# A change to a kernel

A Trainium2 kernel in raw Bass. Each change is traced through the code before it is run; then its result is given, and at the end why.

## The inputs

From the reference program:

~~~python
D_MODEL = 1024
BATCH = 1
SEQ = 256
DEPTH = 1
CHUNK = 64
ATTN_HEADS = 8
ATTN_KV_HEADS = 2
HEAD_DIM = 64
ATTN_WIDTH = ATTN_HEADS * HEAD_DIM
KV_WIDTH = ATTN_KV_HEADS * HEAD_DIM
ATTN_SCALE = HEAD_DIM ** -0.5
IDX_HEADS = 4
IDX_DIM = 64
IDX_ROPE_DIM = 32
IDX_SCALE = (IDX_HEADS ** -0.5) * (IDX_DIM ** -0.5)
IDX_TOPK_MAX = 256
QUERY_BLOCK = 128
POOL_GROUPS = 4
POOL_WINDOWS = (2, 4, 8, 16)
POOL_WIDTH = 512
POOL_GROUP_DIM = POOL_WIDTH // POOL_GROUPS
N_EXPERTS = 32
TOP_K = 4
EXPERT_DIM = D_MODEL
SWIGLU_ALPHA = 1.702
SWIGLU_LIMIT = 7.0
EXPERT_BLOCK = 256
ROPE_THETA = 10000.0
NORM_EPS = 1e-6
IN_SPLITS = (ATTN_WIDTH, KV_WIDTH, KV_WIDTH, IDX_HEADS * IDX_DIM, IDX_DIM, IDX_HEADS, POOL_WIDTH, D_MODEL, D_MODEL)
IN_WIDTH = ATTN_WIDTH + 2 * KV_WIDTH + IDX_HEADS * IDX_DIM + IDX_DIM + IDX_HEADS + POOL_WIDTH + 2 * D_MODEL
kernel_name = "hybrid_dsa_pool_moe_block"
_drawn_inputs = setup_inputs
def setup_inputs(seed: int = 0) -> dict:
    key = jax.random.key(seed)
    ks = jax.random.split(key, 24)
    L = DEPTH
    def normal(k, shape, scale):
        return jax.random.normal(k, shape, jnp.float32) * scale
    x = normal(ks[0], (BATCH, SEQ, D_MODEL), 1.0)
    offsets = jax.random.randint(ks[1], (BATCH, 1), 0, 16, dtype=jnp.int32) * CHUNK
    positions = jnp.arange(SEQ, dtype=jnp.int32)[None, :] + offsets
    return {
        "x": x,
        "positions": positions,
        "norm1_g": 1.0 + normal(ks[2], (L, D_MODEL), 0.05),
        "w_in": normal(ks[3], (L, D_MODEL, IN_WIDTH), D_MODEL ** -0.5),
        "q_norm_g": 1.0 + normal(ks[4], (L, HEAD_DIM), 0.05),
        "k_norm_g": 1.0 + normal(ks[5], (L, HEAD_DIM), 0.05),
        "idx_k_norm_g": 1.0 + normal(ks[6], (L, IDX_DIM), 0.05),
        "idx_k_norm_b": normal(ks[7], (L, IDX_DIM), 0.05),
        "w_branch_attn": normal(ks[8], (L, ATTN_WIDTH, D_MODEL), ATTN_WIDTH ** -0.5),
        "pool_mix_w": normal(ks[9], (L, POOL_GROUPS, POOL_GROUP_DIM, POOL_GROUP_DIM), POOL_GROUP_DIM ** -0.5),
        "pool_scale": 1.0 + normal(ks[10], (L, POOL_WIDTH), 0.05),
        "w_branch_pool": normal(ks[11], (L, POOL_WIDTH, D_MODEL), POOL_WIDTH ** -0.5),
        "w_out": normal(ks[12], (L, D_MODEL, D_MODEL), D_MODEL ** -0.5),
        "norm2_g": 1.0 + normal(ks[13], (L, D_MODEL), 0.05),
        "router_w": normal(ks[14], (L, D_MODEL, N_EXPERTS), D_MODEL ** -0.5),
        "router_b": normal(ks[15], (L, N_EXPERTS), 0.01),
        "w_gate_up": normal(ks[16], (L, N_EXPERTS, D_MODEL, 2 * EXPERT_DIM), D_MODEL ** -0.5),
        "b_gate_up": normal(ks[17], (L, N_EXPERTS, 2 * EXPERT_DIM), 0.02),
        "w_down": normal(ks[18], (L, N_EXPERTS, EXPERT_DIM, D_MODEL), EXPERT_DIM ** -0.5),
        "b_down": normal(ks[19], (L, N_EXPERTS, D_MODEL), 0.02),
    }
def setup_inputs(seed=0):
    import zlib
    import numpy as np
    out = dict(_drawn_inputs(seed))
    spreads = {}
    factors = {'q_norm_g': 2.762, 'b_gate_up': 5.549, 'b_down': 6.459}
    for name, (base, spread) in spreads.items():
        noise = np.random.default_rng([zlib.crc32(name.encode()), seed]).standard_normal(out[name].shape)
        drawn = base * np.exp(spread * noise) if base else spread * noise
        out[name] = __import__('jax').numpy.asarray(drawn.astype(out[name].dtype))
    for name, factor in factors.items():
        out[name] = (out[name] * factor).astype(out[name].dtype)
    return out
~~~

## The kernel

This version passes the check below. Parts that the changes do not touch are left out, as marked.

~~~python
import concourse.bass as bass
from concourse import mybir
from contextlib import ExitStack
P = 128
SEQ = 256
D = 1024
NB = SEQ // P
KC = D // P
HEADS, KV, HD = 8, 2, 64
IH, ID, IROPE = 4, 64, 32
CHUNK = 64
N_SEL = 64
GROUPS, PW = 4, 512
WINDOWS = (2, 4, 8, 16)
E, TOPK = 32, 4
T = 64
PAIRS = E // 2
BANK = 512
C_Q, C_K, C_QI, C_KI, C_POOL, C_GA, C_GP = 0, 512, 768, 1024, 1092, 1604, 2628
IN_W = 3652
EPS = 1e-6
SCALE = HD ** -0.5
IDX_SCALE = (IH ** -0.5) * (ID ** -0.5)
ALPHA, LIMIT = 1.702, 7.0
K_IDENT, K_TRI, K_ONES, K_IOTA, K_INVF = 0, 128, 256, 384, 448
K_W = 480
R_QG, R_KG, R_IG, R_IB, R_RB = 0, 64, 128, 192, 256
R_W = 288
P_G1, P_PS, P_G2 = 0, 8, 12
P_W = 20
SLOTS = 12
PRE_UNITS = 24
PAIR_UNITS = 24
UW = 2048
NEG_MASK = -3.0e38
REPL = -3.4e38
PAD = -3.39e38
BIG_RANK = 1.0e6
TWO_PI = 6.283185307179586
MAGIC = 12582912.0
def two_pi_parts():
    import numpy as np
    c1 = 6.28125
    c2 = float(np.float32(np.floor((TWO_PI - c1) * 2.0 ** 21) / 2.0 ** 21))
    c3 = float(np.float32(TWO_PI - c1 - c2))
    return c1, c2, c3
def block_kernel(nc, x_d, pos_d, w_in, w_a, w_b, w_out, mix_d, router_d, w_gu, w_dn, b_dn,
                 consts_d, bands_d, rows_d, cols_d, bgu_d, out_d):
    f32, i32 = mybir.dt.float32, mybir.dt.int32
    ALU = mybir.AluOpType
    ACT = mybir.ActivationFunctionType
    AX = mybir.AxisListType.X
    ctx = ExitStack()
    with ctx:
        def sb(name, width, dt=f32, parts=P):
            return ctx.enter_context(nc.sbuf_tensor(name, [parts, width], dt))
        def sem(name):
            return ctx.enter_context(nc.semaphore(name))
        def v3(ap, a):
            return ap.rearrange("p (a n) -> p a n", a=a)
        def v4(ap, a, b):
            return ap.rearrange("p (a b n) -> p a b n", a=a, b=b)
        ring = [sb(f"ring{s}", UW) for s in range(SLOTS)]
        consts = sb("consts", K_W)
        rows = sb("rows", R_W)
        cols = sb("cols", P_W)
        bgu_t = sb("bgu", E * KC * 2)
        small = sb("small", 256)
        x_t = sb("x", NB * D)
        xn_t = sb("xn", NB * D)
        hT_t = sb("hT", KC * SEQ)
# ... lines 72 to 82 left out
        rt_t = sb("rt", 2 * NB * SEQ)
        attnT_t = sb("attnT", 4 * SEQ)
        big = sb("big", 6144)
# ... lines 86 to 98 left out
        hT = v3(hT_t[:, :], KC)
# ... lines 100 to 112 left out
        PT = [big[:, 1024:2048].rearrange("p (k h q) -> p k h q", k=1, h=HEADS),
# ... lines 114 to 121 left out
        gu_sb = big[:, 2048:3072]
# ... lines 123 to 132 left out
        rw = v3(pool_t[:, 0:KC * E], KC)
        bank = [ctx.enter_context(nc.psum_tensor(f"bank{j}", [P, BANK], f32)) for j in range(8)]
        PAIR_BANKS = [(0, 1), (2, 3), (4, 5)]
        TB = [bank[6], bank[7]]
        unit_in = [sem(f"unit_in{s}") for s in range(SLOTS)]
        unit_used = [sem(f"unit_used{s}") for s in range(SLOTS)]
        x_in = [sem("x_in0"), sem("x_in1")]
        ident_in, cols_in, small_in, late_in = sem("ident_in"), sem("cols_in"), sem("small_in"), sem("late_in")
        rw_in, bd_in = sem("rw_in"), sem("bd_in")
        act_step, dve_step = sem("act_step"), sem("dve_step")
        xn_ready = sem("xn_ready")
        t_ready = sem("t_ready")
        t_read = [sem("t_read0"), sem("t_read1")]
        job_ready, job_read = sem("job_ready"), sem("job_read")
        gate_out = sem("gate_out")
        ms_ready, root_ready = sem("ms_ready"), sem("root_ready")
        trig_arg, trig_ready = sem("trig_arg"), sem("trig_ready")
        roped = sem("roped")
        relu_ready, relu_used = sem("relu_ready"), sem("relu_used")
        mixedT_ready = sem("mixedT_ready")
        att_masked, att_exp, prob_ready = sem("att_masked"), sem("att_exp"), sem("prob_ready")
        merged_ready, x2_ready, h2_ready = sem("merged_ready"), sem("x2_ready"), sem("h2_ready")
        lg_ready, ex_ready, gates_ready = sem("lg_ready"), sem("ex_ready"), sem("gates_ready")
        n_ready = sem("n_ready")
        out_done = sem("out_done")
        sel_ready, selg_ready, rank_down = sem("sel_ready"), sem("selg_ready"), sem("rank_down")
        gu_done = [sem("guA_done"), sem("guB_done")]
        gu_copied = [sem("guA_copied"), sem("guB_copied")]
        biased, clipped = sem("biased"), sem("clipped")
        sig_ready, act_ready = sem("sig_ready"), sem("act_ready")
        up_ready, prod_ready = sem("up_ready"), sem("prod_ready")
        down_done = sem("down_done")
        d_copied = [sem("d_copied0"), sem("d_copied1")]
        JOBS = ["TA0", "TA1", "S0", "S1", "G0", "G1", "TB0", "TB1", "X0", "X1", "Y0", "Y1", "Y2", "Y3"]
        done = {j: sem(f"{j}_done") for j in JOBS}
        read = {j: sem(f"{j}_read") for j in JOBS}
        groups = [(C_K, 512), (C_KI, 68), (C_Q, 512), (C_POOL, 512),
                  (C_GA, 512), (C_GA + 512, 512), (C_GP, 512), (C_GP + 512, 512)]
        def pre_unit_src(u):
            if u < 16:
                c0, n = groups[u // 2]
                k0 = 4 * (u % 2)
                return w_in[k0 * P:(k0 + 4) * P, c0:c0 + n].rearrange("(k p) n -> p k n", p=P), n * 4
            w, r0 = [(w_a, 16), (w_b, 18), (w_out, 20)][0 if u < 18 else 1 if u < 20 else 2]
            r = (u - r0) * 2 * P
            return w[r:r + 2 * P, :].rearrange("(k p) n -> p k n", p=P), 2 * D
        def pair_unit_src(p, u):
            if u < 16:
                row = (2 * p + u // 8) * D + (u % 8) * P
                return w_gu[bass.ds(row, P), :]
            j = u - 16
            row = (2 * p + j % 2) * D + (j // 2) * 2 * P
            return w_dn[bass.ds(row, 2 * P), :].rearrange("(k p) n -> p k n", p=P)
        (TJ_X, TJ_K, TJ_QI, TJ_KI, TJ_L0, TJ_L1, TJ_Q, TJ_MIX, TJ_POOL, TJ_S0, TJ_S1,
         TJ_P0, TJ_P1, TJ_O, TJ_M, TJ_H2, TJ_R, TJ_RANK, TJ_G) = (
            0, 4, 5, 6, 7, 9, 11, 25, 29, 13, 15, 19, 21, 27, 31, 35, 39, 40, 41)
        BJ_WA, BJ_WB, BJ_WO, BJ_BD = 8, 10, 12, 14
        def short_read(eng, n):
            eng.wait_ge(t_read[0], (n + 1) // 2)
            eng.wait_ge(t_read[1], n // 2)
        block = ctx.enter_context(nc.Block())
        @block.sync
        def _(sp):
            for b in range(NB):
                sp.dma_start(x[:, b, :], x_d[b * P:(b + 1) * P, :]).then_inc(x_in[b], 16)
            def pre_unit(u):
                s = u % SLOTS
                if u >= SLOTS:
                    sp.wait_ge(unit_used[s], u // SLOTS)
                src, w = pre_unit_src(u)
                k = 4 if u < 16 else 2
                sp.dma_start(v3(ring[s][:, 0:w], k), src).then_inc(unit_in[s], 16)
            def pair_unit(p, u, uses):
                s = u % SLOTS
                sp.wait_ge(unit_used[s], uses)
                dst = ring[s][:, :] if u < 16 else v3(ring[s][:, :], 2)
                sp.dma_start(dst, pair_unit_src(p, u)).then_inc(unit_in[s], 16)
            for u in range(PRE_UNITS):
                pre_unit(u)
            for u in range(SLOTS):
                pair_unit(0, u, PRE_UNITS // SLOTS)
            sp.wait_ge(n_ready, 1)
            n = sp.value_load(n_t[0:1, 0:1], min_val=PAIRS, max_val=4 * PAIRS)
            with sp.Fori(0, n - 1) as it:
                here = sp.snap(it % PAIRS)
                after = sp.snap((it + 1) % PAIRS)
                uses1 = sp.snap(2 * it + 3)
                uses2 = sp.snap(2 * it + 4)
                for u in range(SLOTS, PAIR_UNITS):
                    pair_unit(here, u, uses1)
                for u in range(SLOTS):
                    pair_unit(after, u, uses2)
            last_uses = sp.snap(2 * n + 1)
            for u in range(SLOTS, PAIR_UNITS):
                pair_unit(PAIRS - 1, u, last_uses)
            credit = sp.snap(n + 1)
            for j in range(4):
                b, h = j // 2, j % 2
                sp.wait_ge(read[f"Y{j}"], credit)
                sp.dma_start(out_d[b * P:(b + 1) * P, 512 * h:512 * h + 512], x[:, b, 512 * h:512 * h + 512]).then_inc(out_done, 16)
            sp.wait_ge(out_done, 64)
        @block.gpsimd
        def _(pool_e):
            pool_e.dma_start(consts[:, P:K_W], consts_d[:, P:K_W]).then_inc(small_in, 16)
            pool_e.dma_start(rows[:, :], rows_d.to_broadcast([P, R_W])).then_inc(small_in, 16)
            pool_e.dma_start(posi[:, :], pos_d).then_inc(small_in, 16)
            pool_e.dma_start(bands_t, bands_d).then_inc(late_in, 16)
            pool_e.dma_start(mixw, mix_d.rearrange("g c d -> c g d")).then_inc(late_in, 16)
            pool_e.dma_start(bgu_t[:, :], bgu_d).then_inc(late_in, 16)
            pool_e.wait_ge(t_ready, TJ_Q + 2)
            pool_e.dma_start(q_t[0:E, :], b_dn).then_inc(bd_in, 16)
            pool_e.wait_ge(t_ready, TJ_MIX + 2)
            pool_e.dma_start(rw, router_d.rearrange("(k p) e -> p k e", p=P)).then_inc(rw_in, 16)
        @block.scalar
        def _(act):
            steps = [0]
            def step(ins):
                steps[0] += 1
                ins.then_inc(act_step, 1)
                act.wait_ge(act_step, steps[0])
            def evac(dst, src, s):
                return nc.scalar.activation(dst, src, ACT.Copy).then_inc(s, 1)
            def root(col, n, which):
                act.wait_ge(ms_ready, which)
                nc.scalar.activation(small[:, col:col + n], small[:, col:col + n], ACT.Sqrt).then_inc(root_ready, 1)
            for j in JOBS:
                if j.startswith("Y"):
                    act.sem_inc(read[j], 1)
            for s in (*gu_copied, *d_copied, act_ready):
                act.sem_inc(s, 1)
            act.dma_start(ident, consts_d[:, 0:P]).then_inc(ident_in, 16)
            act.dma_start(cols[:, :], cols_d).then_inc(cols_in, 16)
            for b in range(NB):
                act.wait_ge(x_in[b], 16)
                nc.scalar.activation(xn[:, b, :], x[:, b, :], ACT.Square, accum_out=small[:, 128 + b:129 + b]).then_inc(xn_ready, 1)
# ... lines 268 to 272 left out
            def job(j, dst):
                for b in range(NB):
                    act.wait_ge(job_ready, 2 * j + b + 1)
                    n = groups[j][1]
                    src = bank[PAIR_BANKS[j % 3][b]][:, 0:n]
                    nc.scalar.activation(dst[:, b, :], src, ACT.Copy, scale=small[:, 128 + b:129 + b]).then_inc(job_read, 1)
            def gate_job(j, dst, half):
                for b in range(NB):
                    act.wait_ge(job_ready, 2 * j + b + 1)
                    src = bank[PAIR_BANKS[j % 3][b]][:, :]
                    nc.scalar.activation(dst[:, b, half * 512:half * 512 + 512], src, ACT.Sigmoid,
                                         scale=small[:, 128 + b:129 + b]).then_inc(job_read, 1)
            def tcopy(j, dst, n=BANK, func=ACT.Copy):
                act.wait_ge(t_ready, j + 1)
                src = TB[j % 2][:, 0:n]
                if len(dst.shape) == 3:
                    src = v3(src, dst.shape[1])
                if len(dst.shape) == 4:
                    src = v4(src, dst.shape[1], dst.shape[2])
                nc.scalar.activation(dst, src, func).then_inc(t_read[j % 2], 1)
# ... lines 293 to 333 left out
            for b in range(NB):
                nc.scalar.activation(xn[:, b, :], x[:, b, :], ACT.Copy, scale=small[:, 128 + b:129 + b]).then_inc(xn_ready, 1)
            act.wait_ge(lg_ready, 1)
            for b in range(NB):
                nc.scalar.activation(rt_t[:, 128 + 32 * b:160 + 32 * b], rt_t[:, 40 * b:40 * b + E], ACT.Exp,
                                     bias=small[:, 190 + b:191 + b]).then_inc(ex_ready, 1)
            act.wait_ge(t_ready, TJ_G + 1)
            nc.scalar.activation(rt_t[0:E, 256:256 + SEQ], TB[TJ_G % 2][0:E, 0:SEQ], ACT.Copy).then_inc(t_read[TJ_G % 2], 1)
            def take(j, dst, src, count):
                act.wait_ge(done[j], count)
                nc.scalar.activation(dst, src, ACT.Copy).then_inc(read[j], 1)
            def take_gather(count):
                for h in range(2):
                    take(f"G{h}", xg[:, h * 512:h * 512 + 512], TB[h][:, :], count)
            take_gather(1)
            act.wait_ge(n_ready, 1)
            n = act.value_load(n_t[0:1, 0:1], min_val=PAIRS, max_val=4 * PAIRS)
            with act.Fori(0, n) as it:
                c1 = act.snap(it + 1)
                c2 = act.snap(it + 2)
                c21 = act.snap(2 * it + 1)
                c22 = act.snap(2 * it + 2)
                def copy_gu(e, done_count):
                    act.wait_ge(gu_done[e], done_count)
                    for h in range(2):
                        ins = nc.scalar.activation(gu_sb[:, h * 512:h * 512 + 512], bank[2 * e + h][:, :], ACT.Copy)
                    ins.then_inc(gu_copied[e], 1)
                def sigmoid(count):
                    act.wait_ge(clipped, count)
                    nc.scalar.activation(sg, gu1[:, :, 0, :], ACT.Sigmoid, scale=ALPHA).then_inc(sig_ready, 1)
                copy_gu(0, c1)
                for h in range(2):
                    take(f"S{h}", selgT[:, h * P:h * P + P], TB[h][:, 0:P], c1)
                sigmoid(c21)
                copy_gu(1, c1)
                take_gather(c2)
                sigmoid(c22)
                act.wait_ge(down_done, c1)
                nc.scalar.activation(dsb[:, 0:512], bank[4][:, :], ACT.Copy).then_inc(d_copied[0], 1)
        @block.vector
        def _(dve):
            steps = [0]
            def step(ins):
                steps[0] += 1
                ins.then_inc(dve_step, 1)
                dve.wait_ge(dve_step, steps[0])
            V = nc.vector
            rdy = [0]
            def root_and_reciprocal(col, n, scale, which):
                V.tensor_scalar(small[:, col:col + n], small[:, col:col + n], scale, EPS, ALU.mult, ALU.add).then_inc(ms_ready, 1)
                dve.wait_ge(root_ready, 2 * which - 1)
                V.reciprocal(small[:, col:col + n], small[:, col:col + n]).then_inc(root_ready, 1)
                dve.wait_ge(root_ready, 2 * which)
            def gained(j, c0, b, gain):
                dve.wait_ge(t_ready, j + 1)
                g = cols[:, gain + c0:gain + c0 + 4].unsqueeze(2).to_broadcast([P, 4, P])
                V.tensor_tensor(hT[:, c0:c0 + 4, b * P:b * P + P], v3(TB[j % 2][:, :], 4), g, ALU.mult).then_inc(t_read[j % 2], 1)
            dve.wait_ge(cols_in, 16)
            for j in range(4):
                gained(TJ_X + j, 4 * (j % 2), j // 2, P_G1)
            dve.wait_ge(xn_ready, NB)
            root_and_reciprocal(128, 2, 1.0 / D, 1)
            dve.wait_ge(small_in, 48)
            posf = small[:, 188:190]
# ... lines 398 to 406 left out
            step(V.scalar_tensor_tensor(out=angs[4], in0=angs[0], scalar=-1.0, in1=angs[0], op0=ALU.mult, op1=ALU.max))
            V.tensor_scalar(angs[3], angs[4], -1.0, TWO_PI / 4, ALU.mult, ALU.add).then_inc(trig_arg, 1)
            cos = v3(cos_t, NB)
            sin = v3(sin_t, NB)
            def rope(src, outs, nh, half, stride):
                cb = cos[:, :, ::stride].unsqueeze(2).to_broadcast([P, NB, nh, half])
                sb_ = sin[:, :, ::stride].unsqueeze(2).to_broadcast([P, NB, nh, half])
# ... lines 414 to 423 left out
            def head_squares(src, nh, col):
                sq = big[:, 1024:1024 + NB * nh * HD].rearrange("p (b h n) -> p b h n", b=NB, h=nh)
                step(V.tensor_tensor(sq, src, src, ALU.mult))
                step(V.tensor_reduce(out=small[:, col:col + NB * nh], in_=big[:, 1024:1024 + NB * nh * HD].rearrange("p (a n) -> p a n", n=HD),
                                     op=ALU.add, axis=AX))
            def scaled(src, nh, col, gain):
                r = small[:, col:col + NB * nh].rearrange("p (b h) -> p b h", b=NB).unsqueeze(3).to_broadcast([P, NB, nh, HD])
                g = gain.unsqueeze(1).unsqueeze(1).to_broadcast([P, NB, nh, HD])
                step(V.tensor_tensor(src, src, r, ALU.mult))
                step(V.tensor_tensor(src, src, g, ALU.mult))
# ... lines 434 to 509 left out
            def tcopy(j, dst):
                dve.wait_ge(t_ready, j + 1)
                V.tensor_copy(dst, v3(TB[j % 2][:, :], 4)).then_inc(t_read[j % 2], 1)
# ... lines 513 to 521 left out
            def gated(j0, b, gate):
                j = j0 + b
                for h in range(2):
                    dve.wait_ge(job_ready, 2 * j + 1 + h)
                    V.tensor_tensor(gate[:, b, 512 * h:512 * h + 512], bank[PAIR_BANKS[j % 3][h]][:, :],
                                    gate[:, b, 512 * h:512 * h + 512], ALU.mult).then_inc(job_read, 1)
            for b in range(NB):
                gated(BJ_WA, b, siga)
            for b in range(NB):
                gated(BJ_WB, b, sigp)
                dve.wait_ge(job_read, 2 * (BJ_WB + b) + 2)
                V.tensor_tensor(siga[:, b, :], siga[:, b, :], sigp[:, b, :], ALU.add).then_inc(merged_ready, 1)
            for j in (1, 3):
                tcopy(TJ_M + j, hT[:, 4:8, (j // 2) * P:(j // 2) * P + P])
            for b in range(NB):
                j = BJ_WO + b
                for h in range(2):
                    dve.wait_ge(job_ready, 2 * j + 1 + h)
                    V.tensor_tensor(x[:, b, 512 * h:512 * h + 512], bank[PAIR_BANKS[j % 3][h]][:, :],
                                    x[:, b, 512 * h:512 * h + 512], ALU.add).then_inc(job_read, 1)
                dve.wait_ge(job_read, 2 * j + 2)
                dve.sem_inc(x2_ready, 1)
                if b == 0:
                    for g in range(2):
                        gained(TJ_H2 + g, 4 * g, 0, P_G2)
            for g in range(2):
                gained(TJ_H2 + 2 + g, 4 * g, 1, P_G2)
            dve.wait_ge(xn_ready, 2 * NB)
            root_and_reciprocal(128, 2, 1.0 / D, 4)
            lgp = v3(rt_t[:, 0:80], NB)
            rex = v3(rt_t[:, 128:192], NB)
            rwork = v3(rt_t[:, 192:256 + 16], NB)
            rwork = v3(rt_t[:, 512:592], NB)
            msk = v3(rt_t[:, 640:704], NB)
            gex = v3(rt_t[:, 704:768], NB)
            step(V.memset(lgp[:, :, E:E + 8], PAD))
            dve.wait_ge(t_ready, TJ_R + 1)
            lgs = v3(TB[TJ_R % 2][:, 0:SEQ], NB)[:, :, 0:E]
            for b in range(NB):
                ins = V.scalar_tensor_tensor(out=lgp[:, b, 0:E], in0=lgs[:, b, :], scalar=small[:, 128 + b:129 + b],
                                             in1=rows[:, R_RB:R_RB + E], op0=ALU.mult, op1=ALU.add)
            ins.then_inc(t_read[TJ_R % 2], 1)
            dve.wait_ge(t_read[TJ_R % 2], TJ_R // 2 + 1)
            tops = small[:, 204:220]
            for b in range(NB):
                step(V.max(out=tops[:, 8 * b:8 * b + 8], in_=lgp[:, b, 0:E]))
                step(V.memset(tops[:, 8 * b + TOPK:8 * b + 8], PAD))
            V.tensor_scalar(small[:, 190:192], v3(tops, NB)[:, :, 0], -1.0, None, ALU.mult).then_inc(lg_ready, 1)
            for b in range(NB):
                step(V.match_replace(out=rwork[:, b, :], in_to_replace=tops[:, 8 * b:8 * b + 8], in_values=lgp[:, b, :], imm_value=REPL))
            step(V.tensor_scalar(msk, rwork[:, :, 0:E], -3.395e38, None, ALU.is_lt))
            dve.wait_ge(ex_ready, 2)
# ... lines 574 to 578 left out
            step(V.tensor_scalar(notm, msk, -BIG_RANK, BIG_RANK, ALU.mult, ALU.add))
            dve.wait_ge(t_ready, TJ_RANK + 1)
            ranks = v3(TB[TJ_RANK % 2][:, 0:SEQ], NB)[:, :, 0:E]
            step(V.tensor_tensor(rank, ranks, notm, ALU.add))
# ... lines 583 to 585 left out
            for r in (2, 3):
                step(V.scalar_tensor_tensor(out=small[:, 223:224], in0=cnt, scalar=float(r * T), in1=small[:, 223:224], op0=ALU.is_gt, op1=ALU.add))
            V.tensor_scalar(n_t[:, :], small[:, 223:224], float(PAIRS), float(PAIRS), ALU.mult, ALU.add).then_inc(n_ready, 1)
            dve.wait_ge(n_ready, 1)
            dve.sem_inc(t_read[TJ_RANK % 2], 1)
            iota4 = iota.unsqueeze(1).unsqueeze(1).to_broadcast([P, NB, 2, T])
            def make_sel(p):
                r = rank[:, :, bass.ds(2 * p, 2)].unsqueeze(3).to_broadcast([P, NB, 2, T])
                V.tensor_tensor(sel, iota4, r, ALU.is_equal).then_inc(sel_ready, 1)
            def take_xgT(count):
                for h in range(2):
                    dve.wait_ge(done[f"X{h}"], count)
                    g = cols[:, P_G2 + 4 * h:P_G2 + 4 * h + 4].unsqueeze(2).to_broadcast([P, 4, P])
                    V.tensor_tensor(xgT[:, 4 * h:4 * h + 4, :], v3(TB[h][:, :], 4), g, ALU.mult).then_inc(read[f"X{h}"], 1)
            make_sel(0)
            for b in range(NB):
                j = BJ_BD + b
                dve.wait_ge(job_ready, 2 * j + 2)
                for h in range(2):
                    V.tensor_tensor(x[:, b, 512 * h:512 * h + 512], bank[PAIR_BANKS[j % 3][h]][:, :],
                                    x[:, b, 512 * h:512 * h + 512], ALU.add).then_inc(job_read, 1)
            dve.wait_ge(job_read, 2 * (BJ_BD + 2))
            take_xgT(1)
            n = dve.value_load(n_t[0:1, 0:1], min_val=PAIRS, max_val=4 * PAIRS)
            with dve.Fori(0, n) as it:
# ... lines 611 to 614 left out
                dve.wait_ge(sel_ready, c1)
                dve.wait_ge(read["Y3"], c1)
                g = gat[:, :, bass.ds(2 * here, 2)].unsqueeze(3).to_broadcast([P, NB, 2, T])
                V.tensor_tensor(selg, sel, g, ALU.mult).then_inc(selg_ready, 1)
# ... lines 619 to 621 left out
                dve.wait_ge(rank_down, c1)
                dve.wait_ge(done["G1"], c1)
                make_sel(after)
                def swiglu(e):
                    name = "AB"[e]
                    cnt = dve.snap(2 * it + 1 + e)
                    if e == 1:
                        dve.wait_ge(act_ready, dve.snap(2 * it + 2))
                    for h in range(2):
                        j = f"T{name}{h}"
                        dve.wait_ge(done[j], c1)
                        bias = bgu[:, bass.ds(2 * here + e, 1), 4 * h:4 * h + 4, :].rearrange("p e c g -> p (e c) g")
                        V.tensor_tensor(gu1[:, 4 * h:4 * h + 4, :, :], v4(TB[h][:, :], 4, 2),
                                        bias.unsqueeze(3).to_broadcast([P, 4, 2, T]), ALU.add).then_inc(read[j], 1)
                    for h in range(2):
                        dve.wait_ge(read[f"T{name}{h}"], c1)
                    V.tensor_scalar(gu1[:, :, 0, :], gu1[:, :, 0, :], LIMIT, None, ALU.min).then_inc(clipped, 1)
                    V.tensor_scalar(up1, gu1[:, :, 1, :], LIMIT, -LIMIT, ALU.min, ALU.max).then_inc(up_ready, 1)
                    dve.wait_ge(clipped, cnt)
                    dve.wait_ge(up_ready, cnt)
                    V.scalar_tensor_tensor(out=up1, in0=up1, scalar=1.0, in1=gu1[:, :, 0, :],
                                           op0=ALU.add, op1=ALU.mult).then_inc(prod_ready, 1)
                    dve.wait_ge(prod_ready, cnt)
                    dve.wait_ge(sig_ready, cnt)
                    V.tensor_tensor(actT[:, :, T * e:T * e + T], up1, sg, ALU.mult).then_inc(act_ready, 1)
                swiglu(0)
                swiglu(1)
                take_xgT(c2)
                dve.wait_ge(down_done, c1)
                V.tensor_copy(dsb[:, 512:1024], bank[5][:, :]).then_inc(d_copied[1], 1)
                for j in range(4):
                    b, h = j // 2, j % 2
# ... lines 654 to 657 left out
        def _(pe):
            MM = nc.tensor.matmul
            tj = [0]
            def t_job(j):
                assert j == tj[0], (j, tj[0])
                tj[0] += 1
                if j >= 2:
                    pe.wait_ge(t_read[j % 2], j // 2)
                return TB[j % 2]
            def transposes(j, srcs):
                dst = t_job(j)
                for k, s in enumerate(srcs):
                    ins = nc.tensor.transpose(dst[:, k * P:k * P + P], s, ident)
                ins.then_inc(t_ready, 1)
            def unit(u):
                s = u % SLOTS
                pe.wait_ge(unit_in[s], 16 * (u // SLOTS + 1))
                return ring[s]
            def free_unit(u, ins):
                ins.then_inc(unit_used[u % SLOTS], 1)
            def free_banks(j):
                if j >= 3:
                    pe.wait_ge(job_read, 2 * (j - 2))
# ... lines 681 to 698 left out
            def branch(b, j0, u0, nk, lhs, between=None):
                j = j0 + b
                free_banks(j)
                for k in range(nk):
                    if between is not None and k == nk // 2:
                        between()
                    u = u0 + k // 2
                    w = v3(unit(u)[:, :], 2)
                    for h in range(2):
                        ins = MM(bank[PAIR_BANKS[j % 3][h]][:, :], lhs[:, k, b * P:b * P + P], w[:, k % 2, 512 * h:512 * h + 512],
                                 start=k == 0, stop=k == nk - 1)
                        if k == nk - 1:
                            ins.then_inc(job_ready, 1)
                    if b == NB - 1 and k % 2 == 1 and k < nk - 1:
                        free_unit(u, ins)
                if b == NB - 1:
                    pe.wait_ge(job_ready, 2 * (j0 + NB))
                    pe.sem_inc(unit_used[(u0 + nk // 2 - 1) % SLOTS], 1)
            pe.wait_ge(ident_in, 16)
            for b in range(NB):
                pe.wait_ge(x_in[b], 16)
                for g in range(2):
                    transposes(TJ_X + 2 * b + g, [x[:, b, (4 * g + k) * P:(4 * g + k + 1) * P] for k in range(4)])
            short_read(pe, TJ_X + 4)
            for j in range(4):
# ... lines 724 to 730 left out
            for b in range(NB):
                nk = P * (b + 1)
                for par in range(2):
                    dst = t_job((TJ_L0, TJ_L1)[b] + par)
                    for i in range(2):
                        h = 2 * i + par
                        r = 64 * (h % 2)
                        ins = MM(dst[:, i * nk:i * nk + nk], qiT[r:r + 64, h // 2, b * P:b * P + P], kiT_t[r:r + 64, 0:nk],
                                 start=True, stop=True)
                    ins.then_inc(t_ready, 1)
            projection(4)
            pe.wait_ge(roped, 4)
# ... lines 743 to 776 left out
            for b in range(NB):
                dst = t_job(TJ_O + b)
                for kv in range(KV):
                    for par in range(2):
                        for kb in range(b + 1):
                            h0 = 4 * kv + par
                            ins = MM(dst[64 * par:64 * par + 64, kv * 2 * P:(kv + 1) * 2 * P],
                                     kvqi[:, kb, P + 64 * kv:P + 64 * kv + 64], PT[b][:, kb, h0:h0 + 3:2, :],
                                     start=kb == 0, stop=kb == b)
                ins.then_inc(t_ready, 1)
            for j in range(2):
                dst = t_job(TJ_POOL + j)
                for i in range(2):
                    g = 2 * j + i
                    ins = MM(dst[:, i * SEQ:(i + 1) * SEQ], mixw[:, g, :], mixedT[:, g, :], start=True, stop=True)
                ins.then_inc(t_ready, 1)
            for b in range(NB):
                branch(b, BJ_WA, 16, 4, attnT)
# ... lines 795 to 797 left out
            def turn_merged(b):
                pe.wait_ge(merged_ready, b + 1)
                for g in range(2):
                    transposes(TJ_M + 2 * b + g, [siga[:, b, (4 * g + k) * P:(4 * g + k + 1) * P] for k in range(4)])
            def turn_x2(b):
                pe.wait_ge(x2_ready, b + 1)
                for g in range(2):
                    transposes(TJ_H2 + 2 * b + g, [x[:, b, (4 * g + k) * P:(4 * g + k + 1) * P] for k in range(4)])
            turn_merged(0)
            short_read(pe, TJ_M + 2)
            branch(0, BJ_WO, 20, 8, hT, lambda: turn_merged(1))
            short_read(pe, TJ_M + 4)
            branch(1, BJ_WO, 20, 8, hT, lambda: turn_x2(0))
            turn_x2(1)
            pe.wait_ge(rw_in, 16)
            dst = t_job(TJ_R)
            short_read(pe, TJ_H2 + 4)
            for b in range(NB):
                for k in range(KC):
                    ins = MM(dst[:, b * P:b * P + E], hT[:, k, b * P:b * P + P], rw[:, k, :], start=k == 0, stop=k == KC - 1)
            ins.then_inc(t_ready, 1)
            pe.wait_ge(gates_ready, 1)
            dst = t_job(TJ_RANK)
            msk = v3(rt_t[:, 640:704], NB)
            MM(dst[:, 0:E], tri, msk[:, 0, :], start=True, stop=True)
            MM(dst[:, P:P + E], ones, msk[:, 0, :], start=True, stop=False)
            MM(dst[:, P:P + E], tri, msk[:, 1, :], start=False, stop=True)
            MM(dst[:, SEQ:SEQ + E], ones, msk[:, 0, :], start=True, stop=False)
            MM(dst[:, SEQ:SEQ + E], ones, msk[:, 1, :], start=False, stop=True).then_inc(t_ready, 1)
            dst = t_job(TJ_G)
            for b in range(NB):
                ins = MM(dst[0:E, b * P:b * P + P], gat[:, b, :], ident, start=True, stop=True)
            ins.then_inc(t_ready, 1)
            pe.wait_ge(bd_in, 16)
            short_read(pe, TJ_G + 1)
            pe.wait_ge(xn_ready, 3 * NB)
            def gather(count):
                pe.wait_ge(sel_ready, count)
                for h in range(2):
                    for b in range(NB):
                        ins = MM(TB[h][:, :], selb[:, b * P:b * P + P], xn[:, b, 512 * h:512 * h + 512], start=b == 0, stop=b == NB - 1)
                    ins.then_inc(done[f"G{h}"], 1)
            def turn(name, src, h):
                for k in range(4):
                    c = 4 * h + k
                    ins = nc.tensor.transpose(TB[h][:, k * P:k * P + P], src[:, c * P:c * P + P], ident)
                ins.then_inc(done[f"{name}{h}"], 1)
            gather(1)
            for b in range(NB):
                j = BJ_BD + b
                free_banks(j)
                for h in range(2):
                    MM(bank[PAIR_BANKS[j % 3][h]][:, :], rt_t[0:E, 256 + b * P:256 + b * P + P], bd_sb[:, 512 * h:512 * h + 512],
                       start=True, stop=True).then_inc(job_ready, 1)
            for h in range(2):
                pe.wait_ge(read["G0"], 1)
                pe.wait_ge(read["G1"], 1)
                turn("X", xg, h)
            pe.wait_ge(job_read, 2 * (BJ_BD + 2))
            n = pe.value_load(n_t[0:1, 0:1], min_val=PAIRS, max_val=4 * PAIRS)
            with pe.Fori(0, n) as it:
                c1 = pe.snap(it + 1)
                c2 = pe.snap(it + 2)
                a3 = pe.snap(2 * it + 3)
                in1 = pe.snap(32 * it + 48)
                in2 = pe.snap(32 * it + 64)
                def gate_up(e, k):
                    u = 8 * e + k
                    s = u % SLOTS
                    pe.wait_ge(unit_in[s], in1 if u < SLOTS else in2)
                    for h in range(2):
                        for g in range(2):
                            ins = MM(bank[2 * e + h][T * g:T * g + T, :], xgT[:, k, T * e:T * e + T],
                                     ring[s][:, D * g + 512 * h:D * g + 512 * h + 512], start=k == 0, stop=k == KC - 1)
                    ins.then_inc(unit_used[s], 1)
                pe.wait_ge(read["X0"], c1)
                pe.wait_ge(read["X1"], c1)
                pe.wait_ge(gu_copied[0], c1)
                for k in range(KC):
                    gate_up(0, k)
                pe.wait_ge(unit_used[7], pe.snap(2 * it + 3))
                pe.sem_inc(gu_done[0], 1)
                pe.wait_ge(gu_copied[1], c1)
                for k in range(2):
                    gate_up(1, k)
                pe.wait_ge(gu_copied[0], c2)
                pe.wait_ge(read["Y2"], c1)
                turn("TA", gu_sb, 0)
                pe.wait_ge(read["Y3"], c1)
                turn("TA", gu_sb, 1)
                pe.wait_ge(selg_ready, c1)
                for b in range(NB):
                    pe.wait_ge(read[f"TA{b}"], c1)
                    nc.tensor.transpose(TB[b][:, 0:P], selgb[:, b * P:b * P + P], ident).then_inc(done[f"S{b}"], 1)
                for k in range(2, KC):
                    gate_up(1, k)
                pe.wait_ge(unit_used[3], pe.snap(2 * it + 4))
                pe.sem_inc(gu_done[1], 1)
                pe.wait_ge(read["S0"], c1)
                pe.wait_ge(read["S1"], c1)
                gather(c2)
                pe.wait_ge(gu_copied[1], c2)
                for h in range(2):
                    pe.wait_ge(read[f"G{h}"], c2)
                    turn("TB", gu_sb, h)
                for h in range(2):
                    pe.wait_ge(read[f"TB{h}"], c1)
                    turn("X", xg, h)
                pe.wait_ge(act_ready, a3)
                pe.wait_ge(d_copied[0], c1)
                pe.wait_ge(d_copied[1], c1)
                for k2 in range(KC // 2):
                    ws = []
                    for e in range(2):
                        u = 16 + 2 * k2 + e
                        pe.wait_ge(unit_in[u % SLOTS], in2)
                        ws.append(v3(ring[u % SLOTS][:, :], 2))
                    for k in range(2):
                        c = 2 * k2 + k
                        for h in range(2):
                            for e in range(2):
                                ins = MM(bank[4 + h][T * e:T * e + T, :], actT[:, c, T * e:T * e + T],
                                         ws[e][:, k, 512 * h:512 * h + 512], start=c == 0, stop=c == KC - 1)
                                if k == 1 and h == 1:
                                    ins.then_inc(unit_used[(16 + 2 * k2 + e) % SLOTS], 1)
                pe.wait_ge(unit_used[SLOTS - 1], pe.snap(2 * it + 4))
                pe.sem_inc(down_done, 1)
                pe.wait_ge(d_copied[0], c2)
                pe.wait_ge(d_copied[1], c2)
                for j in range(4):
                    b, h = j // 2, j % 2
                    if b == 0:
                        pe.wait_ge(read[f"X{h}"], c2)
                    else:
                        pe.wait_ge(read[f"Y{h}"], c2)
                    MM(TB[h][:, :], selgT[:, b * P:b * P + P], dsb[:, 512 * h:512 * h + 512],
                       start=True, stop=True).then_inc(done[f"Y{j}"], 1)
def constant_tables():
    import numpy as np
# ... lines 937 to 950 left out
def kernel(**inputs):
# ... lines 952 to 957 left out
    rows = np.concatenate([a[k].reshape(-1) for k in ("q_norm_g", "k_norm_g", "idx_k_norm_g", "idx_k_norm_b", "router_b")])
# ... lines 959 to 971 left out
    args = [nc.dram_tensor(k, v.shape, mb.dt.from_np(v.dtype), kind="ExternalInput").ap() for k, v in arrays.items()]
    out = nc.dram_tensor("out_dram", (SEQ, D), mb.dt.float32, kind="ExternalOutput").ap()
# ... lines 974 to 977 left out
~~~

## The check

Each version is built for the chip and then run in the instruction-level simulator with its race detector on. The run must end, and the outputs must be finite and agree with the reference within bounds. A version can fail by a data race, a semaphore race, a deadlock, NaN or inf, wrong values, a read of memory that it has not written, or a refusal by the build. The simulator fills memory that was never written with NaN and refuses most reads of bytes that still belong to an earlier tile.

## Change 1, to the kernel above

~~~diff
--- before.py
+++ after.py
@@ -139,26 +139,26 @@
         x_in = [sem("x_in0"), sem("x_in1")]
         ident_in, cols_in, small_in, late_in = sem("ident_in"), sem("cols_in"), sem("small_in"), sem("late_in")
         rw_in, bd_in = sem("rw_in"), sem("bd_in")
-        act_step, dve_step = sem("act_step"), sem("dve_step")
+        dve_step = sem("dve_step")
         xn_ready = sem("xn_ready")
+        warm_ready = sem("warm_ready")
         t_ready = sem("t_ready")
         t_read = [sem("t_read0"), sem("t_read1")]
         job_ready, job_read = sem("job_ready"), sem("job_read")
-        gate_out = sem("gate_out")
         ms_ready, root_ready = sem("ms_ready"), sem("root_ready")
         trig_arg, trig_ready = sem("trig_arg"), sem("trig_ready")
         roped = sem("roped")
         relu_ready, relu_used = sem("relu_ready"), sem("relu_used")
         mixedT_ready = sem("mixedT_ready")
         att_masked, att_exp, prob_ready = sem("att_masked"), sem("att_exp"), sem("prob_ready")
-        merged_ready, x2_ready, h2_ready = sem("merged_ready"), sem("x2_ready"), sem("h2_ready")
+        merged_ready, x2_ready = sem("merged_ready"), sem("x2_ready")
         lg_ready, ex_ready, gates_ready = sem("lg_ready"), sem("ex_ready"), sem("gates_ready")
         n_ready = sem("n_ready")
         out_done = sem("out_done")
         sel_ready, selg_ready, rank_down = sem("sel_ready"), sem("selg_ready"), sem("rank_down")
         gu_done = [sem("guA_done"), sem("guB_done")]
-        gu_copied = [sem("guA_copied"), sem("guB_copied")]
-        biased, clipped = sem("biased"), sem("clipped")
+        gu_copied = [[sem(f"gu{e}{h}_copied") for h in range(2)] for e in "AB"]
+        clipped = sem("clipped")
         sig_ready, act_ready = sem("sig_ready"), sem("act_ready")
         up_ready, prod_ready = sem("up_ready"), sem("prod_ready")
         down_done = sem("down_done")
@@ -185,7 +185,7 @@
             return w_dn[bass.ds(row, 2 * P), :].rearrange("(k p) n -> p k n", p=P)
         (TJ_X, TJ_K, TJ_QI, TJ_KI, TJ_L0, TJ_L1, TJ_Q, TJ_MIX, TJ_POOL, TJ_S0, TJ_S1,
          TJ_P0, TJ_P1, TJ_O, TJ_M, TJ_H2, TJ_R, TJ_RANK, TJ_G) = (
-            0, 4, 5, 6, 7, 9, 11, 25, 29, 13, 15, 19, 21, 27, 31, 35, 39, 40, 41)
+            0, 4, 5, 6, 7, 9, 11, 25, 29, 13, 15, 19, 21, 27, 31, (35, 38), (37, 40), 41, 42)
         BJ_WA, BJ_WB, BJ_WO, BJ_BD = 8, 10, 12, 14
         def short_read(eng, n):
             eng.wait_ge(t_read[0], (n + 1) // 2)
@@ -245,20 +245,13 @@
             pool_e.dma_start(rw, router_d.rearrange("(k p) e -> p k e", p=P)).then_inc(rw_in, 16)
         @block.scalar
         def _(act):
-            steps = [0]
-            def step(ins):
-                steps[0] += 1
-                ins.then_inc(act_step, 1)
-                act.wait_ge(act_step, steps[0])
-            def evac(dst, src, s):
-                return nc.scalar.activation(dst, src, ACT.Copy).then_inc(s, 1)
             def root(col, n, which):
                 act.wait_ge(ms_ready, which)
                 nc.scalar.activation(small[:, col:col + n], small[:, col:col + n], ACT.Sqrt).then_inc(root_ready, 1)
             for j in JOBS:
                 if j.startswith("Y"):
                     act.sem_inc(read[j], 1)
-            for s in (*gu_copied, *d_copied, act_ready):
+            for s in (*gu_copied[0], *gu_copied[1], *d_copied, act_ready):
                 act.sem_inc(s, 1)
             act.dma_start(ident, consts_d[:, 0:P]).then_inc(ident_in, 16)
             act.dma_start(cols[:, :], cols_d).then_inc(cols_in, 16)
@@ -353,21 +346,19 @@
                 c2 = act.snap(it + 2)
                 c21 = act.snap(2 * it + 1)
                 c22 = act.snap(2 * it + 2)
-                def copy_gu(e, done_count):
-                    act.wait_ge(gu_done[e], done_count)
-                    for h in range(2):
-                        ins = nc.scalar.activation(gu_sb[:, h * 512:h * 512 + 512], bank[2 * e + h][:, :], ACT.Copy)
-                    ins.then_inc(gu_copied[e], 1)
+                def copy_gu(e):
+                    act.wait_ge(gu_done[e], c1)
+                    nc.scalar.activation(gu_sb[:, 0:512], bank[2 * e][:, :], ACT.Copy).then_inc(gu_copied[e][0], 1)
                 def sigmoid(count):
                     act.wait_ge(clipped, count)
                     nc.scalar.activation(sg, gu1[:, :, 0, :], ACT.Sigmoid, scale=ALPHA).then_inc(sig_ready, 1)
-                copy_gu(0, c1)
+                copy_gu(0)
                 for h in range(2):
                     take(f"S{h}", selgT[:, h * P:h * P + P], TB[h][:, 0:P], c1)
                 sigmoid(c21)
-                copy_gu(1, c1)
+                copy_gu(1)
+                sigmoid(c22)
                 take_gather(c2)
-                sigmoid(c22)
                 act.wait_ge(down_done, c1)
                 nc.scalar.activation(dsb[:, 0:512], bank[4][:, :], ACT.Copy).then_inc(d_copied[0], 1)
         @block.vector
@@ -378,7 +369,6 @@
                 ins.then_inc(dve_step, 1)
                 dve.wait_ge(dve_step, steps[0])
             V = nc.vector
-            rdy = [0]
             def root_and_reciprocal(col, n, scale, which):
                 V.tensor_scalar(small[:, col:col + n], small[:, col:col + n], scale, EPS, ALU.mult, ALU.add).then_inc(ms_ready, 1)
                 dve.wait_ge(root_ready, 2 * which - 1)
@@ -388,6 +378,7 @@
                 dve.wait_ge(t_ready, j + 1)
                 g = cols[:, gain + c0:gain + c0 + 4].unsqueeze(2).to_broadcast([P, 4, P])
                 V.tensor_tensor(hT[:, c0:c0 + 4, b * P:b * P + P], v3(TB[j % 2][:, :], 4), g, ALU.mult).then_inc(t_read[j % 2], 1)
+            V.memset(big[:, 1024:1536], 0.0).then_inc(warm_ready, 1)
             dve.wait_ge(cols_in, 16)
             for j in range(4):
                 gained(TJ_X + j, 4 * (j % 2), j // 2, P_G1)
@@ -543,9 +534,12 @@
                 dve.sem_inc(x2_ready, 1)
                 if b == 0:
                     for g in range(2):
-                        gained(TJ_H2 + g, 4 * g, 0, P_G2)
+                        gained(TJ_H2[0] + g, 4 * g, 0, P_G2)
+            raw0 = rt_t[:, 832:832 + E]
+            dve.wait_ge(t_ready, TJ_R[0] + 1)
+            V.tensor_copy(raw0, TB[TJ_R[0] % 2][:, 0:E]).then_inc(t_read[TJ_R[0] % 2], 1)
             for g in range(2):
-                gained(TJ_H2 + 2 + g, 4 * g, 1, P_G2)
+                gained(TJ_H2[1] + g, 4 * g, 1, P_G2)
             dve.wait_ge(xn_ready, 2 * NB)
             root_and_reciprocal(128, 2, 1.0 / D, 4)
             lgp = v3(rt_t[:, 0:80], NB)
@@ -555,15 +549,18 @@
             msk = v3(rt_t[:, 640:704], NB)
             gex = v3(rt_t[:, 704:768], NB)
             step(V.memset(lgp[:, :, E:E + 8], PAD))
-            dve.wait_ge(t_ready, TJ_R + 1)
-            lgs = v3(TB[TJ_R % 2][:, 0:SEQ], NB)[:, :, 0:E]
-            for b in range(NB):
-                ins = V.scalar_tensor_tensor(out=lgp[:, b, 0:E], in0=lgs[:, b, :], scalar=small[:, 128 + b:129 + b],
+            tops = small[:, 204:220]
+            for b in range(NB):
+                j = TJ_R[b]
+                dve.wait_ge(t_ready, j + 1)
+                raw = TB[j % 2][:, 0:E] if b == 1 else raw0
+                ins = V.scalar_tensor_tensor(out=lgp[:, b, 0:E], in0=raw, scalar=small[:, 128 + b:129 + b],
                                              in1=rows[:, R_RB:R_RB + E], op0=ALU.mult, op1=ALU.add)
-            ins.then_inc(t_read[TJ_R % 2], 1)
-            dve.wait_ge(t_read[TJ_R % 2], TJ_R // 2 + 1)
-            tops = small[:, 204:220]
-            for b in range(NB):
+                if b == 0:
+                    step(ins)
+                else:
+                    ins.then_inc(t_read[j % 2], 1)
+                    dve.wait_ge(t_read[j % 2], j // 2 + 1)
                 step(V.max(out=tops[:, 8 * b:8 * b + 8], in_=lgp[:, b, 0:E]))
                 step(V.memset(tops[:, 8 * b + TOPK:8 * b + 8], PAD))
             V.tensor_scalar(small[:, 190:192], v3(tops, NB)[:, :, 0], -1.0, None, ALU.mult).then_inc(lg_ready, 1)
@@ -625,6 +622,8 @@
                 def swiglu(e):
                     name = "AB"[e]
                     cnt = dve.snap(2 * it + 1 + e)
+                    dve.wait_ge(gu_done[e], c1)
+                    V.tensor_copy(gu_sb[:, 512:1024], bank[2 * e + 1][:, :]).then_inc(gu_copied[e][1], 1)
                     if e == 1:
                         dve.wait_ge(act_ready, dve.snap(2 * it + 2))
                     for h in range(2):
@@ -714,6 +713,9 @@
                 if b == NB - 1:
                     pe.wait_ge(job_ready, 2 * (j0 + NB))
                     pe.sem_inc(unit_used[(u0 + nk // 2 - 1) % SLOTS], 1)
+            pe.wait_ge(warm_ready, 1)
+            for k in range(8):
+                MM(bank[5][:, 0:P], big[:, 1024:1152], big[:, 1024:1152], start=True, stop=True)
             pe.wait_ge(ident_in, 16)
             for b in range(NB):
                 pe.wait_ge(x_in[b], 16)
@@ -802,20 +804,21 @@
             def turn_x2(b):
                 pe.wait_ge(x2_ready, b + 1)
                 for g in range(2):
-                    transposes(TJ_H2 + 2 * b + g, [x[:, b, (4 * g + k) * P:(4 * g + k + 1) * P] for k in range(4)])
+                    transposes(TJ_H2[b] + g, [x[:, b, (4 * g + k) * P:(4 * g + k + 1) * P] for k in range(4)])
             turn_merged(0)
             short_read(pe, TJ_M + 2)
             branch(0, BJ_WO, 20, 8, hT, lambda: turn_merged(1))
             short_read(pe, TJ_M + 4)
             branch(1, BJ_WO, 20, 8, hT, lambda: turn_x2(0))
-            turn_x2(1)
             pe.wait_ge(rw_in, 16)
-            dst = t_job(TJ_R)
-            short_read(pe, TJ_H2 + 4)
-            for b in range(NB):
+            for b in range(NB):
+                if b == 1:
+                    turn_x2(1)
+                dst = t_job(TJ_R[b])
+                short_read(pe, TJ_H2[b] + 2)
                 for k in range(KC):
-                    ins = MM(dst[:, b * P:b * P + E], hT[:, k, b * P:b * P + P], rw[:, k, :], start=k == 0, stop=k == KC - 1)
-            ins.then_inc(t_ready, 1)
+                    ins = MM(dst[:, 0:E], hT[:, k, b * P:b * P + P], rw[:, k, :], start=k == 0, stop=k == KC - 1)
+                ins.then_inc(t_ready, 1)
             pe.wait_ge(gates_ready, 1)
             dst = t_job(TJ_RANK)
             msk = v3(rt_t[:, 640:704], NB)
@@ -859,6 +862,7 @@
                 c1 = pe.snap(it + 1)
                 c2 = pe.snap(it + 2)
                 a3 = pe.snap(2 * it + 3)
+                a4 = pe.snap(2 * it + 4)
                 in1 = pe.snap(32 * it + 48)
                 in2 = pe.snap(32 * it + 64)
                 def gate_up(e, k):
@@ -872,36 +876,38 @@
                     ins.then_inc(unit_used[s], 1)
                 pe.wait_ge(read["X0"], c1)
                 pe.wait_ge(read["X1"], c1)
-                pe.wait_ge(gu_copied[0], c1)
+                for h in range(2):
+                    pe.wait_ge(gu_copied[0][h], c1)
                 for k in range(KC):
                     gate_up(0, k)
-                pe.wait_ge(unit_used[7], pe.snap(2 * it + 3))
+                pe.wait_ge(unit_used[7], a3)
                 pe.sem_inc(gu_done[0], 1)
-                pe.wait_ge(gu_copied[1], c1)
+                for h in range(2):
+                    pe.wait_ge(gu_copied[1][h], c1)
                 for k in range(2):
                     gate_up(1, k)
-                pe.wait_ge(gu_copied[0], c2)
-                pe.wait_ge(read["Y2"], c1)
-                turn("TA", gu_sb, 0)
-                pe.wait_ge(read["Y3"], c1)
-                turn("TA", gu_sb, 1)
+                for h in range(2):
+                    pe.wait_ge(read[f"Y{2 + h}"], c1)
+                    pe.wait_ge(gu_copied[0][h], c2)
+                    turn("TA", gu_sb, h)
                 pe.wait_ge(selg_ready, c1)
                 for b in range(NB):
                     pe.wait_ge(read[f"TA{b}"], c1)
                     nc.tensor.transpose(TB[b][:, 0:P], selgb[:, b * P:b * P + P], ident).then_inc(done[f"S{b}"], 1)
                 for k in range(2, KC):
                     gate_up(1, k)
-                pe.wait_ge(unit_used[3], pe.snap(2 * it + 4))
+                pe.wait_ge(unit_used[3], a4)
                 pe.sem_inc(gu_done[1], 1)
-                pe.wait_ge(read["S0"], c1)
-                pe.wait_ge(read["S1"], c1)
+                for h in range(2):
+                    pe.wait_ge(read[f"S{h}"], c1)
+                    pe.wait_ge(gu_copied[1][h], c2)
+                    turn("TB", gu_sb, h)
+                for h in range(2):
+                    pe.wait_ge(read[f"TB{h}"], c1)
                 gather(c2)
-                pe.wait_ge(gu_copied[1], c2)
                 for h in range(2):
                     pe.wait_ge(read[f"G{h}"], c2)
-                    turn("TB", gu_sb, h)
-                for h in range(2):
-                    pe.wait_ge(read[f"TB{h}"], c1)
+                for h in range(2):
                     turn("X", xg, h)
                 pe.wait_ge(act_ready, a3)
                 pe.wait_ge(d_copied[0], c1)
@@ -920,7 +926,7 @@
                                          ws[e][:, k, 512 * h:512 * h + 512], start=c == 0, stop=c == KC - 1)
                                 if k == 1 and h == 1:
                                     ins.then_inc(unit_used[(16 + 2 * k2 + e) % SLOTS], 1)
-                pe.wait_ge(unit_used[SLOTS - 1], pe.snap(2 * it + 4))
+                pe.wait_ge(unit_used[SLOTS - 1], a4)
                 pe.sem_inc(down_done, 1)
                 pe.wait_ge(d_copied[0], c2)
                 pe.wait_ge(d_copied[1], c2)
~~~

### Trace

1. Hunks in order.
 - Semaphores: `act_step`, `gate_out`, `h2_ready`, `biased` go; `warm_ready` comes; `gu_copied` becomes 2x2. The net is one fewer.
 - Job numbers: `TJ_H2=(35,38)`, `TJ_R=(37,40)`, `TJ_RANK=41`, `TJ_G=42`.
 - Scalar: helpers `step` and `evac` removed; five initial increments become seven; `copy_gu` copies only the left half; `sigmoid(c22)` moves ahead of `take_gather(c2)`.
 - Vector: memset of `big[:, 1024:1536]`; `raw0` at `rt_t[:, 832:864]`; router logits per block; right half of `gu_sb` copied inside `swiglu`.
 - PE: eight warm matmuls into bank 5; router split per block; TA and TB wait per half; TB now precedes the gather; `a4` added.

2. Removed names. In the printed lines, nothing still uses `act_step`, `gate_out`, `h2_ready`, `biased`, `rdy` or the scalar `step`/`evac`. Part of the scalar section is left out, so those lines cannot be checked. The tuple has 19 names and 19 values.

3. Job order on PE. `t_job` asserts consecutive numbers. `turn_merged` issues 31 to 34, and `turn_x2(0)` inside `branch(1, ...)` issues 35 and 36. Then b=0 takes 37; b=1 runs `turn_x2(1)` as 38 and 39, then 40; rank takes 41 and G takes 42. The assertion holds.

4. Are the `t_read` counts right after renumbering?
 - Job 37 needs `t_read[1] >= 18`, the odd jobs 1..35. `short_read(37)` needs 19 and 18, which is jobs 0..36. These come from `gained(35)` and `gained(36)`, issued on Vector right after the b=0 add.
 - Job 38 needs `t_read[0] >= 19`, already reached.
 - Job 39 needs `t_read[1] >= 19`, which includes job 37. Its increment is `V.tensor_copy(raw0, ...).then_inc(t_read[TJ_R[0] % 2], 1)`, waiting only for `t_ready >= 38`.
 - Job 40 needs `t_read[0] >= 20` and `short_read(40)` needs 20 and 20, which jobs 38 and 39 provide.
 - Job 41 needs `t_read[1] >= 20`. Job 42 needs `t_read[0] >= 21`, given by the b=1 logits instruction; Vector's own wait is `40 // 2 + 1 = 21`.
 - Rank's `sem_inc` makes `t_read[1]` 21 and G's scalar copy makes `t_read[0]` 22. `short_read(43)` asks for 22 and 21.
 All agree.

5. Can that order lock? Vector reaches the `raw0` wait after both x2 additions, so `x2_ready` is already 2. PE reaches job 37 after branch 1 and `rw_in`; it needs nothing later from Vector. PE stops at job 39 until the copy, and Vector copies before asking for job 38. No cycle follows.

6. Is `raw0` landed when `scalar_tensor_tensor` reads it on the same engine? Program order alone would not be enough, as the Trainium skill's VectorE perf modes page says a DRAIN does not make a same-engine read-after-write safe. Here `gained(39)` waits `t_ready >= 40`. PE posts that only after job 39 waited for `t_read[1] >= 19`, the completion of the copy. The path through PE closes it.
 The bytes 832..863 lie inside `rt_t`, width 1024, beyond the printed ranges ending at 768. The positions of `rank`, `gat` and `notm` are left out; the printed write of `rank` follows the last read of `raw0`.

7. Logits. For b=0 the input is SBUF, and `step(ins)` precedes `V.max`. For b=1 the input is `TB[0][:, 0:E]`, the only PSUM input, and the wait on 21 precedes `V.max`. `lgp` padding is stepped earlier. R0 writes TB[1] and R1 writes TB[0], each as one accumulation group with `start=k == 0`. R0 reads `hT` columns 0..127 while `gained(38)` writes 128..255; these are disjoint. The old readers of 128..255 in `branch(1)` precede job 38 on PE.

8. Rank moves from TB[0] to TB[1], and G from TB[1] to TB[0]. Printed users index with `TJ_RANK % 2` and `TJ_G % 2`. Lines 583 to 585 are left out; the printed count code does not show a bank literal.

9. Warm matmuls. `V.memset(big[:, 1024:1536], 0.0).then_inc(warm_ready, 1)` writes the 128 columns that are read, and `pe.wait_ge(warm_ready, 1)` orders them. Could Vector overwrite `big` under the reads? `head_squares` and any scratch come after `gained`, which waits on TJ_X transposes issued after the warm matmuls; the skill's TensorE page has matmuls complete in program order. Bank 5 has no reader until projection's own groups, whose writes are PE writes too. Zeros give zeros, and the results are never read.

10. `gu_copied` by hand. All four start at 1, from Scalar.
 - Trip 0: PE waits `gu_copied[0][h] >= 1`, fills banks 0 and 1, and raises `gu_done[0]` to 1. Scalar makes `[0][0]` 2, Vector makes `[0][1]` 2. PE waits for 2 before each `turn("TA", gu_sb, h)`; h=0 reads columns 0..511 and h=1 reads 512..1023, matching the writers.
 - Trip 5: waits are 6 then 7, after five earlier copies and then one more. Last trip n-1: n then n+1.
 Could Scalar's initial increment and Vector's meet the same wait of 1 on `[e][1]`? Vector's first increment follows `gu_done[e]`, which PE posts only after having waited for that 1. The increments are ordered.

11. Does the Vector write of `gu_sb[:, 512:1024]` race with PE reads? For e=1, `gu_done[1]` follows `unit_used[3] >= 2*it+4`, the completion of unit 15, issued after both TA turns. For e=0 in the next trip, `gu_done[0]` follows the TB turns. Slot 7 gives 2*it+3 (=`a3`), slot 3 gives 2*it+4 (=`a4`), and slot 11 also gives 2*it+4 after unit 23. The Scalar half has the same guards. Engines read banks 0 and 1, or 2 and 3, separately; PE rewrites a bank only after its own copy count.

12. TB before gather. `turn("TB", gu_sb, h)` waits `read[S{h}] >= c1` before overwriting TB[h]. The gather waits both `read[TB{h}] >= c1`, and X turns wait both `read[G{h}] >= c2`. The final Y waits remain. `gather(c2)` needs `sel_ready >= it+2`, and `make_sel(after)` runs before `swiglu(0)`; its guard `done["G1"] >= c1` refers to the earlier gather.

13. Loop deadlock check. Vector in `swiglu(0)`: copy, TA reads, clip, wait `sig_ready`. Scalar: copy, S, sigmoid. S needs PE, which needs the TA reads already made. Vector then waits `gu_done[1]`, which PE posts after S is issued. Scalar copies, PE turns TB, Vector adds and clips, and Scalar runs `sigmoid(c22)`. Then PE gathers on the TB reads, and Scalar takes it. Had the old order of Scalar stayed, `take_gather` would have waited on TB reads, which Vector makes independently; either way no cycle.

14. Reuse of `sg` and `gu1`: `sigmoid(c22)` waits `clipped >= 2*it+2`, which Vector posts after `act_ready >= 2*it+2`, the completion of the read of `sg`. Vector's e=1 writes to `gu1` come after `sig_ready >= 2*it+1`. These hold despite the copy placed earlier. `xg` is rewritten only after the gather that follows the previous X turns on PE.

15. Weighing. No count or order fails in the printed lines. The riskiest new access is the read of `raw0` without a direct same-engine wait, closed by `gained(39)` through PE's job 39. Remaining doubt lies in left-out uses of removed helpers and in `rt_t` placements. The forecast is a pass.

Verdict before the run: it passes the check (chance of passing: 89 in 100).

### Result

The version passed the check.

## Why change 1 passed

A near version deadlocked:

~~~text
DeadlockException: Deadlock detected!
simulate(): machine quiescent with 18 timeline(s) still parked — deadlock:
  Core 0: PE waits for DVE, DVE waits for PE.
  The program has branches, so an instruction said to be still to come may never run.
  Core 0: PE is stuck at I-1560 (Matmult, kernel.py:661): t_read1 (Sem137) is 18 and must be >= 19. DVE I-873 (TensorTensor, kernel.py:380) would add 1, but DVE
~~~

From that version to this one:

~~~diff
--- before.py
+++ after.py
@@ -536,4 +536,7 @@
                     for g in range(2):
                         gained(TJ_H2[0] + g, 4 * g, 0, P_G2)
+            raw0 = rt_t[:, 832:832 + E]
+            dve.wait_ge(t_ready, TJ_R[0] + 1)
+            V.tensor_copy(raw0, TB[TJ_R[0] % 2][:, 0:E]).then_inc(t_read[TJ_R[0] % 2], 1)
             for g in range(2):
                 gained(TJ_H2[1] + g, 4 * g, 1, P_G2)
@@ -551,7 +554,12 @@
                 j = TJ_R[b]
                 dve.wait_ge(t_ready, j + 1)
-                V.scalar_tensor_tensor(out=lgp[:, b, 0:E], in0=TB[j % 2][:, 0:E], scalar=small[:, 128 + b:129 + b],
-                                       in1=rows[:, R_RB:R_RB + E], op0=ALU.mult, op1=ALU.add).then_inc(t_read[j % 2], 1)
-                dve.wait_ge(t_read[j % 2], j // 2 + 1)
+                raw = TB[j % 2][:, 0:E] if b == 1 else raw0
+                ins = V.scalar_tensor_tensor(out=lgp[:, b, 0:E], in0=raw, scalar=small[:, 128 + b:129 + b],
+                                             in1=rows[:, R_RB:R_RB + E], op0=ALU.mult, op1=ALU.add)
+                if b == 0:
+                    step(ins)
+                else:
+                    ins.then_inc(t_read[j % 2], 1)
+                    dve.wait_ge(t_read[j % 2], j // 2 + 1)
                 step(V.max(out=tops[:, 8 * b:8 * b + 8], in_=lgp[:, b, 0:E]))
                 step(V.memset(tops[:, 8 * b + TOPK:8 * b + 8], PAD))
~~~

The change moves job 37 between PE's transposes for the two blocks. PE enters job 39 through `pe.wait_ge(t_read[j % 2], j // 2)`, so it needs `t_read[1] >= 19`. Odd jobs 1 to 35 give 18, and the nineteenth increment must come from the reader of job 37, the block-0 logits.

In the near version that reader is the `scalar_tensor_tensor` in the logits loop, behind both `gained(TJ_H2[1] + g, ...)` calls. `gained(38)` can run, but `gained(39)` waits for `t_ready >= 40`, which PE posts only after job 39. PE therefore waits for Vector and Vector for PE. The message shows this: `t_read1 (Sem137) is 18 and must be >= 19`, with DVE I-873, a TensorTensor, as the instruction that would add 1. That is `gained(39)`: by the diff's line numbers, line 380 is the `V.tensor_tensor` in `gained`, and job 39 is its only odd job left. The message breaks off before naming what DVE awaits.

Here `V.tensor_copy(raw0, TB[TJ_R[0] % 2][:, 0:E]).then_inc(...)` comes before those calls and waits only for `t_ready >= 38`. It raises `t_read[1]` to 19, so job 39 can start. The block-0 logits then read `raw0`; by then `gained(39)` has waited for job 39, which itself waited for the copy's completion. The deciding rule comes from the code: a bank's reader must come before any wait of its own engine on a later job of that bank.

The trace in hindsight. The forecast was right. Step 5 decided it: PE waits at job 39 until the copy, and "Vector copies before asking for job 38". Step 4 gave the matching count, 19 against 18. A unit in step 6: its "bytes 832..863" are columns of `rt_t`. Step 15 ranks the read of `raw0` as the riskiest access, while the near version failed at the release of TB[1], which steps 4 and 5 had closed. The pass settles, for the simulator, the doubts over left-out uses of removed helpers and over the place of `raw0` in `rt_t`, and the left-out rank lines in step 8. On a chip this is not run.

To carry over. When a PE job is moved between other jobs that alternate over the same two banks, check that the engine reading it releases its bank before that engine waits for a later job in the same bank, and count the release semaphore at that job.
